# A change to a kernel

A Trainium2 kernel in Tile for eight cores. Each change is traced through the code before it is run; then its result is given, and at the end why.

## The inputs

From the reference program:

~~~python
D_MODEL = 1024
BATCH = 1
SEQ = 256
DEPTH = 2
D_MIX = D_MODEL
D_RG = D_MIX // 2
RG_BLOCKS = 8
RG_BLOCK_W = D_RG // RG_BLOCKS
CONV_W = 4
RG_C = 8.0
GLA_HEADS = 4
GLA_VD = D_MIX - D_RG
GLA_KD = GLA_VD // 2
GLA_DK = GLA_KD // GLA_HEADS
GLA_DV = GLA_VD // GLA_HEADS
GLA_RANK = 16
GLA_TAU = 16.0
GLA_CHUNK = 64
D_IN = 2 * D_RG + 2 * GLA_KD + 2 * GLA_VD + GLA_RANK
D_FF = 2816
N_EXPERTS = 8
TOP_K = 2
N_DENSE = (DEPTH + 1) // 2
N_MOE = DEPTH // 2
EPS = 1e-6
kernel_name = "hybrid_rglru_gla_moe_adaln_trunk"
_drawn_inputs = setup_float32
def setup_float32(seed: int = 0) -> dict:
    key = jax.random.key(0)
    ks = jax.random.split(key, 32)
    def nrm(k, shape, scale):
        return scale * jax.random.normal(k, shape, jnp.float32)
    a0 = jax.random.uniform(ks[13], (DEPTH, D_RG), jnp.float32, 0.9, 0.999)
    a_root = a0 ** (1.0 / RG_C)
    rg_lambda = jnp.log(a_root) - jnp.log1p(-a_root)
    return {
        "x": nrm(ks[0], (BATCH, SEQ, D_MODEL), 1.0),
        "c": nrm(ks[1], (BATCH, D_MODEL), 1.0),
        "ada_w": nrm(ks[2], (DEPTH, D_MODEL, 6 * D_MODEL), 0.5 * D_MODEL ** -0.5),
        "ada_b": nrm(ks[3], (DEPTH, 6 * D_MODEL), 0.01),
        "norm_mix_g": 1.0 + nrm(ks[4], (DEPTH, D_MODEL), 0.05),
        "norm_ffn_g": 1.0 + nrm(ks[5], (DEPTH, D_MODEL), 0.05),
        "w_in": nrm(ks[6], (DEPTH, D_MODEL, D_IN), D_MODEL ** -0.5),
        "rg_conv_w": nrm(ks[7], (DEPTH, CONV_W, D_RG), CONV_W ** -0.5),
        "rg_conv_b": nrm(ks[8], (DEPTH, D_RG), 0.01),
        "rg_wa": nrm(ks[9], (DEPTH, RG_BLOCKS, RG_BLOCK_W, RG_BLOCK_W), RG_BLOCK_W ** -0.5),
        "rg_ba": nrm(ks[10], (DEPTH, D_RG), 0.01),
        "rg_wx": nrm(ks[11], (DEPTH, RG_BLOCKS, RG_BLOCK_W, RG_BLOCK_W), RG_BLOCK_W ** -0.5),
        "rg_bx": nrm(ks[12], (DEPTH, D_RG), 0.01),
        "rg_lambda": rg_lambda,
        "gla_wg2": nrm(ks[14], (DEPTH, GLA_RANK, GLA_KD), GLA_RANK ** -0.5),
        "gla_bg": nrm(ks[15], (DEPTH, GLA_KD), 0.1),
        "gla_norm_g": 1.0 + nrm(ks[16], (DEPTH, GLA_DV), 0.05),
        "w_out": nrm(ks[17], (DEPTH, D_MIX, D_MODEL), D_MIX ** -0.5),
        "ffn_w1": nrm(ks[18], (N_DENSE, D_MODEL, D_FF), D_MODEL ** -0.5),
        "ffn_w3": nrm(ks[19], (N_DENSE, D_MODEL, D_FF), D_MODEL ** -0.5),
        "ffn_w2": nrm(ks[20], (N_DENSE, D_FF, D_MODEL), D_FF ** -0.5),
        "router_w": nrm(ks[21], (N_MOE, D_MODEL, N_EXPERTS), D_MODEL ** -0.5),
        "moe_w1": nrm(ks[22], (N_MOE, N_EXPERTS, D_MODEL, D_FF), D_MODEL ** -0.5),
        "moe_w3": nrm(ks[23], (N_MOE, N_EXPERTS, D_MODEL, D_FF), D_MODEL ** -0.5),
        "moe_w2": nrm(ks[24], (N_MOE, N_EXPERTS, D_FF, D_MODEL), D_FF ** -0.5),
        "final_g": 1.0 + nrm(ks[25], (D_MODEL,), 0.05),
    }
def setup_float32(seed=0):
    import zlib
    import numpy as np
    out = dict(_drawn_inputs(seed))
    spreads = {}
    factors = {'rg_conv_b': 4.403, 'rg_ba': 64.0, 'rg_bx': 44.518, 'gla_bg': 3.915, 'gla_norm_g': 3.926}
    for name, (base, spread) in spreads.items():
        noise = np.random.default_rng([zlib.crc32(name.encode()), seed]).standard_normal(out[name].shape)
        drawn = base * np.exp(spread * noise) if base else spread * noise
        out[name] = __import__('jax').numpy.asarray(drawn.astype(out[name].dtype))
    for name, factor in factors.items():
        out[name] = (out[name] * factor).astype(out[name].dtype)
    return out
def setup_inputs():
    return {k: jnp.asarray(v).astype(jnp.bfloat16) for k, v in setup_float32(0).items()}
~~~

## The kernel

This version passes the check below.

~~~python
import ml_dtypes
import numpy as np
from concourse import mybir
import concourse.bass as bass
BF = mybir.dt.bfloat16
F32 = mybir.dt.float32
I32 = mybir.dt.int32
U8 = mybir.dt.uint8
ACT = mybir.ActivationFunctionType
ALU = mybir.AluOpType
AX = mybir.AxisListType
G8 = [list(range(8))]
ALL = ("core_a", "core_b", "hbm")
EPS = 1e-6
SET_LN_EXP = 6
SET_SILU = 18
def input_shard_spec():
    return {
        "c": (None, ALL),
        "ada_w": (None, ALL, None),
        "rg_conv_w": (None, None, ALL),
        "rg_conv_b": (None, ALL),
        "rg_wa": (None, ALL, None, None),
        "rg_ba": (None, ALL),
        "rg_wx": (None, ALL, None, None),
        "rg_bx": (None, ALL),
        "rg_lambda": (None, ALL),
        "gla_wg2": (None, None, ("core_a", "core_b")),
        "gla_bg": (None, ("core_a", "core_b")),
        "gla_norm_g": (None, "hbm"),
        "ffn_w1": (None, None, ALL),
        "ffn_w3": (None, None, ALL),
        "ffn_w2": (None, ALL, None),
        "moe_w1": (None, ("core_a", "core_b"), None, "hbm"),
        "moe_w3": (None, ("core_a", "core_b"), None, "hbm"),
        "moe_w2": (None, ("core_a", "core_b"), "hbm", None),
    }
def kernel(tc, ins, outs):
    nc = tc.nc
    out = outs[0]
    V, S, T, P, SP = nc.vector, nc.scalar, nc.tensor, nc.gpsimd, nc.sync
    DATA = mybir.DependencyReason.DATA
    def after(i, j, cls=mybir.DependencyClass.NoSync):
        tc.add_manual_dep(i.ins, j.ins.name, mybir.DependencyInfo(cls, DATA), reason="order")
    group = []
    def table(i):
        ld = S.add_instruction(mybir.InstLoadActFuncSet(
            act_func_set_id=i, name=nc.get_next_instruction_name(), engine=mybir.EngineType.Activation))
        for g in group:
            after(ld, g)
        group[:] = [ld]
    def act(o, i, func, **k):
        ins_ = S.activation(o, i, func, **k)
        if func in (ACT.Exp, ACT.Ln, ACT.Silu):
            after(ins_, group[0])
            group.append(ins_)
        return ins_
    table(SET_LN_EXP)
    bulk = []
    def load(o, i, ahead=3):
        d_ = SP.dma_start(out=o, in_=i)
        if len(bulk) >= ahead:
            after(d_, bulk[-ahead], mybir.DependencyClass.Sync)
        bulk.append(d_)
    jj, ii = np.meshgrid(np.arange(128), np.arange(128), indexing="ij")
    tri = (jj < ii).astype(np.float32)
    iota = np.repeat(np.arange(256, dtype=np.float32)[None, :], 128, axis=0)
    idc = nc.inline_tensor(np.eye(128, dtype=np.float32), "ident_c")
    tic = nc.inline_tensor(np.concatenate([tri, iota], axis=1).astype(ml_dtypes.bfloat16), "tri_iota_c")
    msk = ((jj <= ii) & (jj // 64 == ii // 64)).astype(np.uint8)
    mskc = nc.inline_tensor(np.concatenate([msk, msk], axis=1), "mask_c")
    oh = np.zeros((8, 128, 16), np.float32)
    for p in range(8):
        for e in range(2):
            oh[p, :, e * 8 + 2 * (p // 2) + e] = 1.0
    ohc = nc.inline_tensor(oh, "onehot_c")
    colc = np.zeros((128, 8), np.float32)
    colc[:64, 0], colc[64:, 0] = -8.0, -40.0
    colc[:64, 1], colc[64:, 1] = 1.5957691216057308, 1.0
    colc[:64, 2], colc[64:, 2] = 1.5957691216057308 * 0.044715, 0.0
    colc[:64, 3], colc[64:, 4] = 1.0, 1.0
    colc[:, 5] = EPS
    colcc = nc.inline_tensor(colc, "cols_c")
    pid = SP.partition_id()
    head = pid // 2
    with (
        tc.sbuf_pool(name="cst", bufs=1) as cst,
        tc.sbuf_pool(name="wts", bufs=1) as wts,
        tc.sbuf_pool(name="act", bufs=1) as acp,
        tc.sbuf_pool(name="rot", bufs=2) as rot,
        tc.psum_pool(name="pers", bufs=1) as pers,
        tc.psum_pool(name="ps", bufs=4) as psp,
    ):
        def psf():
            return psp.tile([128, 512], F32, tag="ps", name="psf")
        def psb():
            return psp.tile([128, 1024], BF, tag="ps", name="psb")
        bank = [pers.tile([128, 512], F32, name=f"bank{i}") for i in range(4)]
        cT = cst.tile([128, 1], BF, name="cT")
        SP.dma_start(out=cT[:], in_=ins["c"].rearrange("o p -> p o"))
        adaw = [[None] * 3 for _ in range(2)]
        for l in range(2):
            for q in range(3):
                adaw[l][q] = wts.tile([128, 2048], BF, tag=f"A{l}{q}", name=f"adaw{l}{q}")
        SP.dma_start(out=adaw[0][0][:], in_=ins["ada_w"][0, :, 0:2048])
        xt = acp.tile([128, 2, 1024], BF, tag="E0", name="xt")
        for i in range(2):
            S.dma_start(out=xt[:, i, :], in_=ins["x"][0, i * 128:(i + 1) * 128, :])
        idf = cst.tile([128, 128], F32, name="idf")
        P.dma_start(out=idf[:], in_=idc[:, :])
        col = cst.tile([128, 8], F32, name="col")
        P.dma_start(out=col[:], in_=colcc[:, :])
        xo = acp.tile([32, 1024], BF, tag="rc0", name="xo")
        SP.dma_start(out=xo[:], in_=ins["x"][0, bass.ds(pid * 32, 32), :])
        AB = cst.tile([96, 128], BF, name="AB")
        S.dma_start(out=AB[:], in_=ins["ada_b"].rearrange("l (j p) -> (l j) p", p=128))
        NR = cst.tile([40, 128], BF, name="NR")
        S.dma_start(out=NR[0:16, :], in_=ins["norm_mix_g"].rearrange("l (k p) -> (l k) p", p=128))
        S.dma_start(out=NR[16:32, :], in_=ins["norm_ffn_g"].rearrange("l (k p) -> (l k) p", p=128))
        S.dma_start(out=NR[32:40, :], in_=ins["final_g"].rearrange("(k p) -> k p", p=128))
        VR = cst.tile([32, 128], BF, name="VR")
        P.memset(VR[:], 0.0)
        WM = [cst.tile([64, 192], BF, name=f"WM{l}") for l in range(2)]
        wg2 = [cst.tile([16, 64], BF, name=f"wg2{l}") for l in range(2)]
        P.dma_start(out=VR[2:4, 0:64], in_=ins["rg_bx"][:, :])
        P.dma_start(out=VR[2:4, 64:128], in_=ins["rg_ba"][:, :])
        P.dma_start(out=VR[4:6, 0:64], in_=ins["rg_conv_b"][:, :])
        P.dma_start(out=VR[6:14, 0:64], in_=ins["rg_conv_w"].rearrange("l t c -> (l t) c"))
        P.dma_start(out=VR[14:16, 0:64], in_=ins["gla_bg"][:, :])
        P.dma_start(out=VR[0:2, 0:64], in_=ins["rg_lambda"][:, :])
        P.dma_start(out=VR[16:18, 64:128], in_=ins["gla_norm_g"][:, :])
        for l in range(2):
            P.dma_start(out=wg2[l][:], in_=ins["gla_wg2"][l])
            P.dma_start(out=WM[l][:, 0:64], in_=ins["rg_wx"][l, 0])
            P.dma_start(out=WM[l][:, 64:128], in_=ins["rg_wa"][l, 0])
        mask = cst.tile([128, 256], U8, name="mask")
        P.dma_start(out=mask[:], in_=mskc[:, :])
        rw = cst.tile([128, 8, 8], BF, name="rw")
        P.dma_start(out=rw[:], in_=ins["router_w"][0].rearrange("(k p) e -> p k e", p=128))
        win, wout, wfr = [None] * 2, [None] * 2, [None] * 2
        def load_win(l):
            w = wts.tile([128, 8, 512], BF, tag=f"win{l}", name=f"win{l}")
            wf = cst.tile([128, 8, 16], BF, name=f"wf{l}")
            src = ins["w_in"][l].rearrange("(k p) c -> p k c", p=128)
            load(wf[:], src[:, :, 2560:2576])
            cols = [
                (64, pid * 64, 64),
                (128, 512 + pid * 64, 64),
                (192, 2048 + pid * 64, 64),
                (256, 1024 + head * 64, 64),
                (320, 1280 + head * 64, 64),
                (384, 1536 + pid * 64, 64),
                (448, 1536 + head * 128 + (head * 2 + 1 - pid) * 64, 64),
            ]
            for o, c0, n in cols:
                load(w[:, :, o:o + n], src[:, :, bass.ds(c0, n)])
            win[l], wfr[l] = w, wf
        def load_wout(l):
            wo = wts.tile([128, 1024], BF, tag=f"wout{l}", name=f"wout{l}")
            load(wo[0:64, :], ins["w_out"][l, bass.ds(pid * 64, 64), :])
            load(wo[64:128, :], ins["w_out"][l, bass.ds(512 + pid * 64, 64), :])
            wout[l] = wo
        load_win(0)
        for q in (1, 2):
            load(adaw[0][q][:], ins["ada_w"][0, :, q * 2048:(q + 1) * 2048])
        load_wout(0)
        w1s = wts.tile([128, 2816], BF, tag="F1", name="w1s")
        w3s = wts.tile([128, 2816], BF, tag="F3", name="w3s")
        w2s = wts.tile([128, 3072], BF, tag="F2", name="w2s")
        w1v, w3v = (t[:].rearrange("p (k c) -> p k c", k=8) for t in (w1s, w3s))
        w2v = w2s[:].rearrange("p (m c) -> p m c", m=3)
        load(w1v, ins["ffn_w1"][0].rearrange("(k p) c -> p k c", p=128))
        load(w3v, ins["ffn_w3"][0].rearrange("(k p) c -> p k c", p=128))
        load(w2v[:, 0:2, :], ins["ffn_w2"][0, 0:256, :].rearrange("(m p) c -> p m c", p=128))
        load(w2v[0:96, 2, :], ins["ffn_w2"][0, 256:352, :])
        for q in range(3):
            load(adaw[1][q][:], ins["ada_w"][1, :, q * 2048:(q + 1) * 2048])
        load_win(1)
        load_wout(1)
        ohs = cst.tile([128, 16], F32, name="ohs")
        load(ohs[:], ohc[bass.ds(pid, 1), :, :].rearrange("o p e -> (o p) e"))
        mw1 = [[None] * 8 for _ in range(2)]
        mw3 = [[None] * 8 for _ in range(2)]
        mw2 = [None] * 22
        def load_moe13(e, k):
            for nm, d in (("moe_w1", mw1), ("moe_w3", mw3)):
                t = wts.tile([128, 1408], BF, name=f"{nm}{e}{k}")
                load(t[:], ins[nm][0, e, k * 128:(k + 1) * 128, :])
                d[e][k] = t[:]
        w2src = ins["moe_w2"][0].rearrange("e (m p) c -> p (e m) c", p=128)
        def load_moe2(u0, n, tag, width):
            t = wts.tile([128, width], BF, tag=tag, name=f"mw2_{u0}")
            v = t[:, 0:n * 1024].rearrange("p (m c) -> p m c", c=1024)
            if u0 < 11 < u0 + n:
                a = 11 - u0
                load(v[:, 0:a, :], ins["moe_w2"][0, 0, u0 * 128:1408, :].rearrange("(m p) c -> p m c", p=128))
                load(v[:, a:n, :], ins["moe_w2"][0, 1, 0:(n - a) * 128, :].rearrange("(m p) c -> p m c", p=128))
            else:
                e, r0 = u0 // 11, (u0 % 11) * 128
                load(v, ins["moe_w2"][0, e, r0:r0 + n * 128, :].rearrange("(m p) c -> p m c", p=128))
            for i in range(n):
                mw2[u0 + i] = v[:, i, :]
        idb = cst.tile([128, 128], BF, name="idb")
        V.tensor_copy(idb[:], idf[:])
        id8 = cst.tile([96, 96], BF, name="id8")
        V.tensor_scalar(id8[:], idf[0:96, 0:96], 0.125, None, ALU.mult)
        ones = cst.tile([128, 128], BF, name="ones")
        P.memset(ones[:], 1.0)
        ti = cst.tile([128, 384], BF, name="ti")
        P.dma_start(out=ti[:], in_=tic[:, :])
        trib, iotab = ti[:, 0:128], ti[:, 128:384]
        for i in range(4):
            V.memset(bank[i][:], 0.0)
        rx = acp.tile([64, 260], BF, name="rx")
        P.memset(rx[:], 0.0)
        sT = acp.tile([128, 256], BF, name="sT")
        P.memset(sT[:], 0.0)
        La = acp.tile([64, 256], F32, name="La")
        P.memset(La[:], 0.0)
        cs = cst.tile([128, 4], F32, name="cs")
        V.tensor_scalar(cs[:, 3:4], cT[:], -40.0, None, ALU.max)
        act(cs[:, 0:1], cs[:, 3:4], ACT.Exp, scale=-1.0)
        V.tensor_scalar(cs[:, 1:2], cs[:, 0:1], 1.0, None, ALU.add)
        V.reciprocal(cs[:, 2:3], cs[:, 1:2])
        cact = cst.tile([128, 1], BF, name="cact")
        V.tensor_mul(cact[:], cs[:, 2:3], cs[:, 3:4])
        def exchange(o, i, **k):
            with tc.collective(replica_groups=G8, shared_outs=[o], sems=1) as cc:
                (r,) = cc.sems
                inc = cc.remote_dma_broadcast_einops(o, i, remote_sem=r, **k)
                cc.wait_inc(r, inc, acquire=[o])
        mods = [cst.tile([128, 48], F32, name=f"mod{l}") for l in range(2)]
        def mod_part(l, q0, q1, tag):
            n = (q1 - q0) * 16
            pm = psf()
            T.matmul(pm[:, 0:n], AB[:], id8[:, l * 48 + q0 * 16:l * 48 + q1 * 16], start=True, stop=False, skip_group_check=True)
            for q in range(q0, q1):
                for j in range(16):
                    cidx = (q - q0) * 16 + j
                    T.matmul(pm[:, cidx:cidx + 1], adaw[l][q][:, j * 128:(j + 1) * 128], cact[:], start=False, stop=True, skip_group_check=True)
            mp = cst.tile([128, n], F32, name=f"mp{tag}")
            V.tensor_copy(mp[:], pm[:, 0:n])
            mr = cst.tile([128, 8, 48], F32, tag="mr", name=f"mr{tag}")
            mv = mr[:].rearrange("p r f -> p (r f)")[:, 0:8 * n].rearrange("p (r f) -> p r f", r=8)
            exchange(mv, mp[:], repeat="R p f -> S p R f")
            V.tensor_reduce(mods[l][:, q0 * 16:q1 * 16], mv.rearrange("p r f -> p f r"), AX.X, ALU.add)
        Am = [cst.tile([128, 8], F32, name=f"Am{l}") for l in range(2)]
        Af = [cst.tile([128, 8], F32, name=f"Af{l}") for l in range(2)]
        ng = cst.tile([128, 72], F32, name="ng")
        vt = ng[:, 40:72]
        def mkA(dst, l, m, goff):
            V.scalar_tensor_tensor(dst[:], mods[l][:, m * 8:(m + 1) * 8], 1.0, ng[:, goff:goff + 8], ALU.add, ALU.mult)
        mod_part(0, 0, 1, "a")
        pt = psb()
        T.transpose(pt[:, 0:40], NR[:, :], idb[0:40, 0:40])
        V.tensor_copy(ng[:, 0:40], pt[:, 0:40])
        mkA(Am[0], 0, 1, 0)
        epst = col[:, 5:6]
        xn = acp.tile([128, 2, 1024], BF, tag="E1", name="xn")
        ssx = cst.tile([128, 8], F32, name="ssx")
        for i in range(2):
            act(xn[:, i, :], xt[:, i, :], ACT.Square, accum_out=ssx[:, i:i + 1])
        act(ssx[:, 2:4], ssx[:, 0:2], ACT.Ln, bias=epst, scale=1.0 / 1024)
        act(ssx[:, 4:6], ssx[:, 2:4], ACT.Exp, scale=-0.5)
        for i in range(2):
            V.tensor_scalar(xn[:, i, :], xt[:, i, :], ssx[:, 4 + i:5 + i], None, ALU.mult)
        hT = acp.tile([128, 8, 256], BF, tag="E2", name="hT0")
        for g in range(2):
            pk = psb()
            for u in range(4):
                for i in range(2):
                    T.transpose(pk[:, u * 256 + i * 128:u * 256 + (i + 1) * 128], xn[:, i, (g * 4 + u) * 128:(g * 4 + u + 1) * 128], idb[:])
            for u in range(4):
                k = g * 4 + u
                if k % 2 == 0:
                    V.tensor_scalar(hT[:, k, :], pk[:, u * 256:(u + 1) * 256], Am[0][:, k:k + 1], mods[0][:, k:k + 1], ALU.mult, ALU.add)
                else:
                    act(hT[:, k, :], pk[:, u * 256:(u + 1) * 256], ACT.Identity, bias=mods[0][:, k:k + 1], scale=Am[0][:, k:k + 1])
        def fold_f(l):
            pw = psb()
            for k in range(8):
                T.transpose(pw[0:16, k * 128:(k + 1) * 128], wfr[l][:, k, :], idb[:])
            wt_ = acp.tile([16, 1024], BF, tag="rc1", name="wft")
            V.tensor_copy(wt_[:], pw[0:16, :])
            pf = psf()
            for k in range(8):
                T.matmul(pf[:, k * 64:(k + 1) * 64], wt_[:, k * 128:(k + 1) * 128], wg2[l][:], start=True, stop=True)
            act(win[l][:, :, 0:64], pf[:].rearrange("p (k c) -> p k c", k=8), ACT.Copy)
        fold_f(0)
        pt2 = psb()
        T.transpose(pt2[:, 0:32], VR[:, :], idb[0:32, 0:32])
        V.tensor_copy(vt, pt2[:, 0:32])
        V.memset(ng[0:64, 56:58], 1.0)
        WT, bri, cneg = [], [], []
        def small(l):
            P.tensor_copy(WM[l][:, 128:192], idf[0:64, 0:64])
            wt = cst.tile([64, 4, 192], BF, name=f"WT{l}")
            for t in range(4):
                P.tensor_scalar(wt[:, t, :], WM[l][:], vt[0:64, 6 + l * 4 + t:7 + l * 4 + t], None, ALU.mult)
            WT.append(wt)
            cbb = cst.tile([64, 1], BF, name=f"cbb{l}")
            V.tensor_copy(cbb[:], vt[0:64, 4 + l:5 + l])
            pb = psf()
            T.matmul(pb[:, 0:1], WM[l][:, 0:128], cbb[:], start=True, stop=True)
            b = cst.tile([128, 1], F32, name=f"bri{l}")
            V.tensor_tensor(b[:], pb[:, 0:1], vt[:, 2 + l:3 + l], ALU.add)
            bri.append(b)
            y = cst.tile([64, 6], F32, name=f"sp{l}")
            lam = vt[0:64, l:l + 1]
            act(y[:, 0:1], lam, ACT.Abs)
            act(y[:, 1:2], y[:, 0:1], ACT.Exp, scale=-1.0)
            act(y[:, 2:3], y[:, 1:2], ACT.Ln, bias=1.0)
            V.tensor_scalar(y[:, 3:4], lam, -1.0, 0.0, ALU.mult, ALU.max)
            V.tensor_tensor(y[:, 4:5], y[:, 3:4], y[:, 2:3], ALU.add)
            cn = cst.tile([64, 2], F32, name=f"cneg{l}")
            V.tensor_scalar(cn[:, 0:1], y[:, 4:5], -8.0, None, ALU.mult)
            V.tensor_scalar(cn[:, 1:2], y[:, 4:5], -16.0, None, ALU.mult)
            cneg.append(cn)
        small(0)
        xT = acp.tile([128, 8, 32], F32, name="xT")
        po = psb()
        for k in range(8):
            T.transpose(po[:, k * 32:(k + 1) * 32], xo[:, k * 128:(k + 1) * 128], idb[0:32, 0:32])
        V.tensor_copy(xT[:].rearrange("p k t -> p (k t)"), po[:, 0:256])
        def b3(ap, n):
            return ap.unsqueeze(2).to_broadcast([ap.shape[0], ap.shape[1], n])
        def t256(tag, p=128, dt=F32):
            return acp.tile([128, 256 if dt == F32 else 512], dt, tag=tag, name=tag)
        def mixer(l, rhs, tok, between=None):
            w = win[l]
            z1, z3, z2, zv = bank
            for z, o in ((z1, 0), (z3, 128), (z2, 256)):
                for k in range(8):
                    T.matmul(z[:, 0:256], w[:, k, o:o + 128], rhs(k), start=k == 0, stop=k == 7)
                if o == 0:
                    V.tensor_copy(rx[:, 3:259], z1[64:128, 0:256])
            bg = vt[0:64, 14 + l:15 + l]
            t1, t2, bs = (t256(f"m{i}") for i in range(3))
            t1, t2 = t1[0:64, :], t2[0:64, :]
            act(t1, z1[0:64, 0:256], ACT.Abs, bias=bg)
            V.tensor_scalar(t2, z1[0:64, 0:256], bg, 0.0, ALU.add, ALU.min)
            act(t1, t1, ACT.Exp, scale=-1.0)
            act(t1, t1, ACT.Ln, bias=1.0)
            bs = bs[0:64, :]
            V.tensor_tensor_scan(bs, t2, t1, 0.0, ALU.add, ALU.subtract)
            bs4 = bs.rearrange("p (c t) -> p c t", t=64)
            pri, pu = psf(), psf()
            for t in range(4):
                T.matmul(pri[:, 0:256], WT[l][:, t, 0:128], rx[:, t:t + 256], start=t == 0, stop=t == 3)
            for t in range(4):
                T.matmul(pu[0:64, 0:256], WT[l][:, t, 128:192], rx[:, t:t + 256], start=t == 0, stop=t == 3)
            if tok is not None:
                for i in range(2):
                    for k in range(8):
                        T.matmul(zv[:, i * 128:(i + 1) * 128], tok(k, i), w[:, k, 384:512], start=k == 0, stop=k == 7)
            else:
                for k in range(8):
                    T.matmul(zv[:, 0:256], w[:, k, 384:512], rhs(k), start=k == 0, stop=k == 7)
            if between is not None:
                between()
            d, e1, e2 = (t256(f"m{i}")[0:64, :] for i in range(3, 6))
            V.tensor_tensor(d.rearrange("p (c t) -> p c t", t=64), bs4, bs4[:, :, 31:32].to_broadcast([64, 4, 64]), ALU.subtract)
            act(e2, d, ACT.Exp, scale=-1.0 / 16)
            act(e1, d, ACT.Exp, scale=1.0 / 16)
            qk = acp.tile([64, 2, 256], BF, name="qk")
            kl, ql = qk[:, 0, :], qk[:, 1, :]
            V.tensor_tensor(kl, z2[64:128, 0:256], e2, ALU.mult)
            V.scalar_tensor_tensor(ql, z2[0:64, 0:256], 0.125, e1, ALU.mult, ALU.mult)
            sc = acp.tile([64, 6], F32, name="sc")
            V.tensor_tensor(sc[:, 0:3], bs4[:, 1:4, 31], bs4[:, 0:3, 31], ALU.subtract)
            act(sc[:, 3:6], sc[:, 0:3], ACT.Exp, scale=1.0 / 16)
            sx = t256("m6")
            V.tensor_scalar(sx[:], pri[:, 0:256], bri[l][:], -40.0, ALU.add, ALU.max)
            act(sx[:], sx[:], ACT.Exp, scale=-1.0)
            act(sx[:], sx[:], ACT.Ln, bias=1.0)
            r, a = (t256(f"m{i}")[0:64, :] for i in (0, 1))
            act(r, sx[64:128, :], ACT.Exp, scale=-1.0)
            act(a, r, ACT.Exp, scale=cneg[l][:, 0:1])
            act(r, r, ACT.Exp, scale=cneg[l][:, 1:2])
            V.tensor_scalar(r, r, 0.99999994, None, ALU.min)
            act(La[:, 1:256], r[:, 1:256], ACT.Ln, scale=-1.0, bias=1.0)
            V.scalar_tensor_tensor(r, La[:], 0.5, sx[0:64, :], ALU.mult, ALU.subtract)
            act(r, r, ACT.Exp)
            V.scalar_tensor_tensor(r, pu[0:64, 0:256], vt[0:64, 4 + l:5 + l], r, ALU.add, ALU.mult)
            hh = t256("m3")[0:64, :]
            V.tensor_tensor_scan(hh, a, r, 0.0, ALU.mult, ALU.add)
            xc, gq = t256("m7"), t256("m8")
            V.tensor_scalar(xc[:], z3[:, 0:256], col[:, 0:1], None, ALU.max)
            P.tensor_tensor(gq[:], xc[:], xc[:], ALU.mult)
            P.tensor_scalar(gq[:], gq[:], col[:, 2:3], col[:, 1:2], ALU.mult, ALU.add)
            P.tensor_tensor(gq[:], gq[:], xc[:], ALU.mult)
            act(gq[:], gq[:], ACT.Exp, scale=-1.0)
            act(gq[:], gq[:], ACT.Ln, bias=1.0)
            act(gq[:], gq[:], ACT.Exp, scale=-1.0)
            V.scalar_tensor_tensor(gq[:], gq[:], vt[:, 16 + l:17 + l], xc[:], ALU.mult, ALU.mult)
            v = acp.tile([128, 256], BF, name="v")
            if tok is not None:
                V.tensor_copy(v[:], zv[:, 0:256])
            else:
                vf = acp.tile([128, 256], BF, tag="vf", name="vf")
                act(vf[:], zv[:, 0:256], ACT.Copy)
                pv = psb()
                for i in range(2):
                    T.transpose(pv[:, i * 128:(i + 1) * 128], vf[:, i * 128:(i + 1) * 128], idb[:])
                V.tensor_copy(v[:], pv[:, 0:256])
            pk = psb()
            for i in range(2):
                T.transpose(pk[:, i * 64:(i + 1) * 64], kl[:, i * 128:(i + 1) * 128], idb[0:64, 0:64])
            kT = acp.tile([128, 2, 2, 64], BF, name="kT")
            V.tensor_tensor(
                kT[:],
                pk[:, 0:128].rearrange("p (i d) -> p i d", i=2).unsqueeze(2).to_broadcast([128, 2, 2, 64]),
                col[:, 3:5].unsqueeze(1).unsqueeze(3).to_broadcast([128, 2, 2, 64]), ALU.mult)
            pss = psf()
            for i in range(2):
                T.matmul(pss[:, i * 128:(i + 1) * 128], kl[:, i * 128:(i + 1) * 128], ql[:, i * 128:(i + 1) * 128], start=True, stop=True)
            U = psf()
            for n in range(3):
                T.matmul(U[0:64, n * 128:(n + 1) * 128], kT[:, n // 2, n % 2, :], v[:, (n // 2) * 128:(n // 2 + 1) * 128], start=True, stop=True)
            V.copy_predicated(sT[:], mask[:], pss[:, 0:256])
            R = acp.tile([64, 3, 128], BF, name="R")
            V.tensor_scalar(R[:, 0, :], U[0:64, 0:128], sc[:, 3:4], None, ALU.mult)
            St = acp.tile([64, 2, 128], F32, tag="m9", name="St")
            V.tensor_scalar(St[:, 0, :], U[0:64, 0:128], sc[:, 3:4], None, ALU.mult)
            U1 = acp.tile([64, 2, 128], F32, tag="m10", name="U1")
            V.tensor_tensor(U1[:, 0, :], St[:, 0, :], U[0:64, 128:256], ALU.add)
            V.tensor_scalar(R[:, 1, :], U1[:, 0, :], sc[:, 4:5], None, ALU.mult)
            V.scalar_tensor_tensor(U1[:, 1, :], U1[:, 0, :], sc[:, 4:5], U[0:64, 256:384], ALU.mult, ALU.add)
            V.tensor_scalar(R[:, 2, :], U1[:, 1, :], sc[:, 5:6], None, ALU.mult)
            oT = psf()
            for i in range(2):
                T.matmul(oT[:, i * 128:(i + 1) * 128], v[:, i * 128:(i + 1) * 128], sT[:, i * 128:(i + 1) * 128], start=True, stop=False, skip_group_check=True)
                for n in ((1,), (2, 3))[i]:
                    T.matmul(oT[:, n * 64:(n + 1) * 64], R[:, n - 1, :], ql[:, n * 64:(n + 1) * 64], start=False, stop=True, skip_group_check=True)
            osq = acp.tile([128, 256], BF, tag="vf", name="osq")
            act(osq[:], oT[:, 0:256], ACT.Square)
            pn = psf()
            T.matmul(pn[:, 0:256], ones[:], osq[:], start=True, stop=True)
            V.tensor_tensor(gq[64:128, :], oT[0:64, 0:256], gq[64:128, :], ALU.mult)
            rs = t256("m4")[64:128, :]
            act(rs, pn[64:128, 0:256], ACT.Ln, bias=epst[64:128, :], scale=1.0 / 128)
            act(rs, rs, ACT.Exp, scale=-0.5)
            mix = acp.tile([128, 256], BF, name="mix")
            V.tensor_tensor(mix[0:64, :], hh, gq[0:64, :], ALU.mult)
            V.tensor_tensor(mix[64:128, :], gq[64:128, :], rs, ALU.mult)
            return mix
        class Reduce:
            def __init__(self):
                self.snd = [rot.tile([128, 8, 4, 32], BF, name="snd") for _ in range(2)]
                self.prs = [None, None]
            def put(self, g, pt_, perm=False):
                h, o = g // 2, (g % 2) * 2
                dst = self.snd[h][:, :, o:o + 2, :].rearrange("p s k t -> p k s t")
                src = pt_[:, 0:512].rearrange("p (k s t) -> p k s t", k=2, s=8)
                if g % 2 == 0:
                    V.tensor_copy(dst, src)
                else:
                    act(dst, src, ACT.Copy)
            def go(self, h):
                rcv = acp.tile([128, 8, 128], BF, tag=f"rc{h}", name=f"rcv{h}")
                exchange(rcv[:], self.snd[h][:].rearrange("p s k t -> p s (k t)"), rearrange="R p S f -> S p R f")
                pr = psf()
                for r in range(8):
                    T.matmul(pr[:, 0:128], idb[:], rcv[:, r, :], start=r == 0, stop=r == 7)
                self.prs[h] = pr
        def resid_norm(rd, gt, A):
            xs = acp.tile([128, 8, 32], BF, name="xs")
            xa = acp.tile([128, 8, 32], F32, name="xa")
            pn = psf()
            for h in range(2):
                k4 = slice(h * 4, h * 4 + 4)
                tm = rot.tile([128, 4, 32], F32, name="tm")
                V.tensor_tensor(tm[:], rd.prs[h][:, 0:128].rearrange("p (k t) -> p k t", k=4), b3(gt[:, k4], 32), ALU.mult)
                V.tensor_tensor(xT[:, k4, :], xT[:, k4, :], tm[:], ALU.add)
                act(xs[:, k4, :], xT[:, k4, :], ACT.Square)
                V.tensor_tensor(xa[:, k4, :], xT[:, k4, :], b3(A[:, k4], 32), ALU.mult)
                for k in range(h * 4, h * 4 + 4):
                    T.matmul(pn[:, 0:32], ones[:], xs[:, k, :], start=k == 0, stop=k == 7)
            rs = rot.tile([128, 32], F32, name="rsn")
            act(rs[:], pn[:, 0:32], ACT.Ln, bias=epst, scale=1.0 / 1024)
            act(rs[:], rs[:], ACT.Exp, scale=-0.5)
            return xa, rs
        def mul_rs(dst, xa, rs, h):
            k4 = slice(h * 4, h * 4 + 4)
            V.tensor_tensor(dst, xa[:, k4, :], rs[:].unsqueeze(1).to_broadcast([128, 4, 32]), ALU.mult)
        def norm_gather(l, xa, rs, sh, tag):
            ev = acp.tile([128, 2, 8, 4, 32], BF, tag=tag, name="ev")
            h = acp.tile([128, 2, 4, 32], BF, tag="hs", name="hsend")
            for f in range(2):
                k4 = slice(f * 4, f * 4 + 4)
                mul_rs(xa[:, k4, :], xa, rs, f)
                V.tensor_tensor(h[:, f], xa[:, k4, :], b3(sh[:, k4], 32), ALU.add)
                exchange(ev[:, f].rearrange("p r k t -> p r (k t)"), h[:, f].rearrange("p k t -> p (k t)"), repeat="R p f -> S p R f")
            return lambda k: ev[:, k // 4, :, k % 4, :]
        def wout_partial(l, mix):
            rd = Reduce()
            for g in range(4):
                pt_ = psf()
                for u in range(2):
                    k = g * 2 + u
                    T.matmul(pt_[:, u * 256:(u + 1) * 256], wout[l][:, k * 128:(k + 1) * 128], mix[:], start=True, stop=True)
                rd.put(g, pt_)
                if g % 2:
                    rd.go(g // 2)
            return rd
        def early():
            mod_part(0, 1, 3, "b")
            mkA(Af[0], 0, 4, 16)
        mix = mixer(0, lambda k: hT[:, k, :], lambda k, i: hT[:, k, i * 128:(i + 1) * 128], early)
        rd = wout_partial(0, mix)
        for e in range(2):
            for k in range(8):
                load_moe13(e, k)
        mod_part(1, 0, 3, "c")
        mkA(Am[1], 1, 1, 8)
        mkA(Af[1], 1, 4, 24)
        fold_f(1)
        small(1)
        load_moe2(0, 4, "win0", 4096)
        u = 4
        for l in range(2):
            for q in range(3):
                load_moe2(u, 2, f"A{l}{q}", 2048)
                u += 2
        xa, rs = resid_norm(rd, mods[0][:, 16:24], Af[0])
        evk = norm_gather(0, xa, rs, mods[0][:, 24:32], "E0")
        table(SET_SILU)
        fa = acp.tile([128, 3, 256], BF, name="fa")
        for m, (o, n) in enumerate(((0, 128), (128, 128), (256, 96))):
            pa = psf()
            for j, wv in enumerate((w1v, w3v)):
                for k in range(8):
                    T.matmul(pa[0:n, j * 256:(j + 1) * 256], wv[:, k, o:o + n], evk(k), start=k == 0, stop=k == 7)
            ft = rot.tile([128, 256], F32, tag="r1k", name="ft")
            act(ft[0:n, :], pa[0:n, 0:256], ACT.Silu)
            V.tensor_tensor(fa[0:n, m, :], ft[0:n, :], pa[0:n, 256:512], ALU.mult)
        table(SET_LN_EXP)
        rd = Reduce()
        for g in range(4):
            pt_ = psf()
            for u_ in range(2):
                kk = g * 2 + u_
                for m, n in enumerate((128, 128, 96)):
                    T.matmul(pt_[:, u_ * 256:(u_ + 1) * 256], w2v[0:n, m, kk * 128:(kk + 1) * 128], fa[0:n, m, :], start=m == 0, stop=m == 2)
            rd.put(g, pt_)
            if g % 2:
                rd.go(g // 2)
        load_moe2(16, 2, "F1", 2816)
        load_moe2(18, 2, "F3", 2816)
        load_moe2(20, 2, "F2", 3072)
        xa, rs = resid_norm(rd, mods[0][:, 40:48], Am[1])
        evk1 = norm_gather(1, xa, rs, mods[1][:, 0:8], "E1")
        mix = mixer(1, evk1, None)
        rd = wout_partial(1, mix)
        xa, rs = resid_norm(rd, mods[1][:, 16:24], Af[1])
        rwf = cst.tile([128, 8, 8], F32, name="rwf")
        P.tensor_copy(rwf[:], rw[:])
        h2b = acp.tile([128, 8, 32], BF, tag="hs", name="h2b")
        pl = psf()
        pt_ = psb()
        pay = acp.tile([32, 1032], BF, tag="rc0", name="pay")
        for f in range(2):
            k4 = slice(f * 4, f * 4 + 4)
            mul_rs(xa[:, k4, :], xa, rs, f)
            V.tensor_tensor(xa[:, k4, :], xa[:, k4, :], b3(mods[1][:, 24 + f * 4:28 + f * 4], 32), ALU.add)
            P.tensor_copy(h2b[:, k4, :], xa[:, k4, :])
            for k in range(f * 4, f * 4 + 4):
                T.matmul(pl[0:32, 0:8], xa[:, k, :], rwf[:, k, :], start=k == 0, stop=k == 7)
        for f in range(2):
            for k in range(f * 4, f * 4 + 4):
                T.transpose(pt_[0:32, k * 128:(k + 1) * 128], h2b[:, k, :], idb[:])
            act(pay[:, f * 512:(f + 1) * 512], pt_[0:32, f * 512:(f + 1) * 512], ACT.Copy)
        lg = acp.tile([32, 64], F32, name="lg")
        V.tensor_copy(lg[:, 0:8], pl[0:32, 0:8])
        V.max(lg[:, 8:16], lg[:, 0:8])
        V.tensor_scalar(lg[:, 16:17], lg[:, 8:9], -1.0, None, ALU.mult)
        act(lg[:, 24:32], lg[:, 0:8], ACT.Exp, bias=lg[:, 16:17])
        act(lg[:, 17:18], lg[:, 9:10], ACT.Exp, bias=lg[:, 16:17])
        V.tensor_scalar(lg[:, 18:19], lg[:, 17:18], 1.0, None, ALU.add)
        V.reciprocal(lg[:, 19:20], lg[:, 18:19])
        V.tensor_scalar(lg[:, 32:40], lg[:, 0:8], lg[:, 9:10], lg[:, 19:20], ALU.is_ge, ALU.mult)
        V.tensor_tensor(pay[:, 1024:1032], lg[:, 32:40], lg[:, 24:32], ALU.mult)
        table(SET_SILU)
        hg = acp.tile([128, 2, 1032], BF, tag="E0", name="hg")
        exchange(hg[:], pay[:], repeat="R (a j) f -> S (R a) j f", sizes={"j": 2})
        gs = acp.tile([128, 2, 2, 8], F32, name="gs")
        V.tensor_tensor(gs[:], hg[:, :, 1024:1032].unsqueeze(2).to_broadcast([128, 2, 2, 8]),
                        ohs[:].rearrange("p (e f) -> p e f", e=2).unsqueeze(1).to_broadcast([128, 2, 2, 8]), ALU.mult)
        gt = acp.tile([128, 2, 2], F32, name="gt")
        V.tensor_reduce(gt[:], gs[:], AX.X, ALU.add)
        sel = acp.tile([128, 2, 2], F32, name="sel")
        V.tensor_scalar(sel[:], gt[:], 0.0, None, ALU.is_gt)
        selb = acp.tile([128, 2, 2], BF, name="selb")
        V.tensor_copy(selb[:], sel[:])
        pp = psf()
        T.matmul(pp[:, 4:6], ones[:], selb[:, 0, :], start=True, stop=False, skip_group_check=True)
        T.matmul(pp[:, 4:6], ones[:], selb[:, 1, :], start=False, stop=True, skip_group_check=True)
        T.matmul(pp[:, 0:2], trib, selb[:, 0, :], start=False, stop=True, skip_group_check=True)
        T.matmul(pp[:, 2:4], ones[:], selb[:, 0, :], start=False, stop=False, skip_group_check=True)
        T.matmul(pp[:, 2:4], trib, selb[:, 1, :], start=False, stop=True, skip_group_check=True)
        cnt = acp.tile([1, 2], I32, name="cnt")
        V.tensor_scalar(cnt[:], pp[0:1, 4:6], 1.0, None, ALU.max)
        pos = acp.tile([128, 2, 2], F32, name="pos")
        V.tensor_copy(pos[:].rearrange("p a b -> p (a b)"), pp[:, 0:4])
        G = wts.tile([128, 2, 2, 256], BF, tag="wout0", name="G")
        for e in range(2):
            for j in range(2):
                V.tensor_scalar(G[:, j, e, :], iotab, pos[:, j, e:e + 1], sel[:, j, e:e + 1], ALU.is_equal, ALU.mult)
        sr = [T.shape_register(e) for e in range(2)]
        for e in range(2):
            n = T.value_load(cnt[0:1, e:e + 1], min_val=1, max_val=256)
            T.move_shape([sr[e]], [[(1, n)]])
        def dmm(e, o, lhsT, rhs, **k):
            T.matmul(o.shape_from_register(sr[e]), lhsT, rhs.shape_from_register(sr[e]), **k)
        xg = [acp.tile([128, 512], BF, tag=f"m{k}", name=f"xg{k}") for k in range(8)]
        for k in range(8):
            b = bank[k % 4]
            for e in range(2):
                for j in range(2):
                    dmm(e, b[:, e * 256:(e + 1) * 256], hg[:, j, k * 128:(k + 1) * 128], G[:, j, e, :], start=j == 0, stop=j == 1)
            if k % 2 == 0:
                V.tensor_copy(xg[k][:], b[:])
            else:
                act(xg[k][:], b[:], ACT.Copy)
        Gw = wts.tile([128, 2, 2, 256], BF, tag="wout1", name="Gw")
        for e in range(2):
            for j in range(2):
                P.tensor_scalar(Gw[:, j, e, :], iotab, pos[:, j, e:e + 1], gt[:, j, e:e + 1], ALU.is_equal, ALU.mult)
        GT = acp.tile([128, 4, 256], BF, tag="rc1", name="GT")
        ma_ = wts.tile([128, 8, 2, 256], BF, tag="win1", name="ma")
        ma = [ma_[:, m] for m in range(8)] + [acp.tile([128, 2, 256], BF, tag=f"m{m}", name=f"ma{m}")[:] for m in (8, 9, 10)]
        it = 0
        for e in range(2):
            for m in range(11):
                b = bank[it % 4]
                it += 1
                for j, w in enumerate((mw1, mw3)):
                    for k in range(8):
                        dmm(e, b[:, j * 256:(j + 1) * 256], w[e][k][:, m * 128:(m + 1) * 128], xg[k][:, e * 256:(e + 1) * 256], start=k == 0, stop=k == 7)
                ft = rot.tile([128, 256], F32, tag="r1k", name="ft")
                act(ft[:], b[:, 0:256], ACT.Silu)
                V.tensor_tensor(ma[m][:, e, :], ft[:], b[:, 256:512], ALU.mult)
            pg = psb()
            for s in range(2):
                for j in range(2):
                    T.transpose(pg[:, s * 256 + j * 128:s * 256 + (j + 1) * 128], Gw[:, j, e, s * 128:(s + 1) * 128], idb[:])
            V.tensor_copy(GT[:, e * 2:e * 2 + 2, :].rearrange("p s (a j) -> p s j a", j=2),
                          pg[:, 0:512].rearrange("p (s j a) -> p s j a", s=2, j=2))
        table(SET_LN_EXP)
        rd = Reduce()
        pt_ = None
        for k in range(8):
            b = bank[k % 4]
            for e in range(2):
                for m in range(11):
                    dmm(e, b[:, e * 256:(e + 1) * 256], mw2[e * 11 + m][:, k * 128:(k + 1) * 128], ma[m][:, e, :], start=m == 0, stop=m == 10)
            y = rot.tile([128, 512], BF, tag="r1k", name="y")
            act(y[:], b[:], ACT.Copy)
            py = psb()
            for s in range(4):
                T.transpose(py[:, s * 128:(s + 1) * 128], y[:, s * 128:(s + 1) * 128], idb[:])
            ys = rot.tile([128, 512], BF, name="ys")
            V.tensor_copy(ys[:], py[:, 0:512])
            if k % 2 == 0:
                pt_ = psf()
            for s in range(4):
                T.matmul(pt_[:, (k % 2) * 256:(k % 2 + 1) * 256], ys[:, s * 128:(s + 1) * 128], GT[:, s, :], start=s == 0, stop=s == 3)
            if k % 2:
                rd.put(k // 2, pt_)
                if k % 4 == 3:
                    rd.go(k // 4)
        xa, rs = resid_norm(rd, mods[1][:, 40:48], ng[:, 32:40])
        fin = acp.tile([128, 8, 32], BF, name="fin")
        pfn = psb()
        fo = acp.tile([32, 1024], BF, tag="rc0", name="fo")
        for f in range(2):
            mul_rs(fin[:, f * 4:f * 4 + 4, :], xa, rs, f)
            for k in range(f * 4, f * 4 + 4):
                T.transpose(pfn[0:32, k * 128:(k + 1) * 128], fin[:, k, :], idb[:])
            if f == 0:
                V.tensor_copy(fo[:, 0:512], pfn[0:32, 0:512])
            else:
                act(fo[:, 512:1024], pfn[0:32, 512:1024], ACT.Copy)
        fe = acp.tile([128, 2, 1024], BF, tag="E2", name="fe")
        exchange(fe[:], fo[:], repeat="R (a j) f -> S (R a) j f", sizes={"j": 2})
        SP.dma_start(out=out[0].rearrange("(p j) f -> p j f", j=2), in_=fe[:])
~~~

## The check

Each version is built for the chip and then run in the instruction-level simulator with its race detector on. The run must end, and the outputs must be finite and agree with the reference within bounds. A version can fail by a data race, a semaphore race, a deadlock, NaN or inf, wrong values, a read of memory that it has not written, or a refusal by the build. The simulator fills memory that was never written with NaN and refuses most reads of bytes that still belong to an earlier tile. Tile gives a tile its slot at its first write; tiles of one tag take their slots in the order in which the code first writes them, while other ready work may be reordered; a deadlock over slots is found when the kernel is built. The race detector takes semaphore waits and drains, with what follows from them, as order. Queue order serves between TensorE's matmuls and transposes, except in the row-tile case below; on another engine it does not order a compute instruction's write after an earlier compute instruction's read, whatever the distance. It also counts as data races, when nothing orders them, two engines on one PSUM bank and 32-partition quadrant, reads included; two matmuls from different row tiles of one tiling mode into one bank and quadrant; and two Pool instructions in which different Q7 cores both read or both write the same 16 partitions, the cores being counted from each operand's start partition. A wait on an engine's compute instruction covers its earlier compute instructions. Most reads of SBUF or PSUM bytes last written under another tensor's name are refused, padding included.

## Change 1, to the kernel above

~~~diff
--- before.py
+++ after.py
@@ -448,6 +448,7 @@
             def __init__(self):
                 self.snd = [rot.tile([128, 8, 4, 32], BF, name="snd") for _ in range(2)]
                 self.prs = [None, None]
+                self.rcv = [None, None]
             def put(self, g, pt_, perm=False):
                 h, o = g // 2, (g % 2) * 2
                 dst = self.snd[h][:, :, o:o + 2, :].rearrange("p s k t -> p k s t")
@@ -456,13 +457,17 @@
                     V.tensor_copy(dst, src)
                 else:
                     act(dst, src, ACT.Copy)
-            def go(self, h):
-                rcv = acp.tile([128, 8, 128], BF, tag=f"rc{h}", name=f"rcv{h}")
-                exchange(rcv[:], self.snd[h][:].rearrange("p s k t -> p s (k t)"), rearrange="R p S f -> S p R f")
+            def send(self, h):
+                self.rcv[h] = acp.tile([128, 8, 128], BF, tag=f"rc{h}", name=f"rcv{h}")
+                exchange(self.rcv[h][:], self.snd[h][:].rearrange("p s k t -> p s (k t)"), rearrange="R p S f -> S p R f")
+            def sum(self, h):
                 pr = psf()
                 for r in range(8):
-                    T.matmul(pr[:, 0:128], idb[:], rcv[:, r, :], start=r == 0, stop=r == 7)
+                    T.matmul(pr[:, 0:128], idb[:], self.rcv[h][:, r, :], start=r == 0, stop=r == 7)
                 self.prs[h] = pr
+            def go(self, h):
+                self.send(h)
+                self.sum(h)
         def resid_norm(rd, gt, A):
             xs = acp.tile([128, 8, 32], BF, name="xs")
             xa = acp.tile([128, 8, 32], F32, name="xa")
@@ -626,7 +631,7 @@
         for e in range(2):
             for j in range(2):
                 P.tensor_scalar(Gw[:, j, e, :], iotab, pos[:, j, e:e + 1], gt[:, j, e:e + 1], ALU.is_equal, ALU.mult)
-        GT = acp.tile([128, 4, 256], BF, tag="rc1", name="GT")
+        GT = acp.tile([128, 4, 256], BF, name="GT")
         ma_ = wts.tile([128, 8, 2, 256], BF, tag="win1", name="ma")
         ma = [ma_[:, m] for m in range(8)] + [acp.tile([128, 2, 256], BF, tag=f"m{m}", name=f"ma{m}")[:] for m in (8, 9, 10)]
         it = 0
@@ -648,27 +653,41 @@
                           pg[:, 0:512].rearrange("p (s j a) -> p s j a", s=2, j=2))
         table(SET_LN_EXP)
         rd = Reduce()
-        pt_ = None
-        for k in range(8):
+        ys_, py_, y_, pts = {}, {}, {}, {}
+        def down(k):
             b = bank[k % 4]
             for e in range(2):
                 for m in range(11):
                     dmm(e, b[:, e * 256:(e + 1) * 256], mw2[e * 11 + m][:, k * 128:(k + 1) * 128], ma[m][:, e, :], start=m == 0, stop=m == 10)
-            y = rot.tile([128, 512], BF, tag="r1k", name="y")
-            act(y[:], b[:], ACT.Copy)
+            y_[k] = rot.tile([128, 512], BF, tag="r1k", name="y")
+            act(y_[k][:], b[:], ACT.Copy)
+        def turn(k):
             py = psb()
             for s in range(4):
-                T.transpose(py[:, s * 128:(s + 1) * 128], y[:, s * 128:(s + 1) * 128], idb[:])
-            ys = rot.tile([128, 512], BF, name="ys")
-            V.tensor_copy(ys[:], py[:, 0:512])
+                T.transpose(py[:, s * 128:(s + 1) * 128], y_[k][:, s * 128:(s + 1) * 128], idb[:])
+            ys_[k] = rot.tile([128, 512], BF, name="ys")
+            V.tensor_copy(ys_[k][:], py[:, 0:512])
+        def scatter(k):
             if k % 2 == 0:
-                pt_ = psf()
+                pts[k // 2] = psf()
+            p_ = pts[k // 2]
             for s in range(4):
-                T.matmul(pt_[:, (k % 2) * 256:(k % 2 + 1) * 256], ys[:, s * 128:(s + 1) * 128], GT[:, s, :], start=s == 0, stop=s == 3)
+                T.matmul(p_[:, (k % 2) * 256:(k % 2 + 1) * 256], ys_[k][:, s * 128:(s + 1) * 128], GT[:, s, :], start=s == 0, stop=s == 3)
             if k % 2:
-                rd.put(k // 2, pt_)
+                rd.put(k // 2, p_)
                 if k % 4 == 3:
-                    rd.go(k // 4)
+                    rd.send(k // 4)
+        ET = mybir.EngineType
+        with tc.manual_schedule(engines={ET.PE, ET.Activation, ET.DVE}):
+            for s_ in range(10):
+                if s_ < 8:
+                    down(s_)
+                if 0 <= s_ - 1 < 8:
+                    turn(s_ - 1)
+                if 0 <= s_ - 2 < 8:
+                    scatter(s_ - 2)
+            rd.sum(0)
+            rd.sum(1)
         xa, rs = resid_norm(rd, mods[1][:, 40:48], ng[:, 32:40])
         fin = acp.tile([128, 8, 32], BF, name="fin")
         pfn = psb()
~~~

### Trace

1. Hunks in order.
- Hunk 1 adds `self.rcv = [None, None]`, a Python list only.
- Hunk 2 splits `go` into `send` (tag `rc{h}` tile plus `exchange`) and `sum` (one `psf()` and eight matmuls). `go` calls both.
- Hunk 3 moves `GT` from tag `rc1` to a default tag of its own in `acp`. Its shape is [128, 4, 256] BF.
- Hunk 4 splits the last loop into `down`, `turn` and `scatter`, skewed over ten trips inside `tc.manual_schedule` for PE, Activation and DVE. Both `sum` calls move to the end. It touches `bank[0..3]`, tag `ps` (4 slots), `r1k` (2), `ys` (2), `snd`, `rc0` and `rc1`.

2. Hunks 1 and 2: is `rcv` read before it is written? `send(h)` stores the tile and the exchange lands in it, with `cc.wait_inc(r, inc, acquire=[o])`. `sum(h)` then reads `self.rcv[h][:, r, :]` under the same tile name. The earlier users (`wout_partial` and the dense FFN) call `go`, which is the old body in the old order. This closes on `self.send(h)` followed by `self.sum(h)`.

3. `down`, trips by hand. Trip 0: PE fills `bank[0]`, and ACT copies it to `y_[0]`. Trip 4: PE writes `bank[0]` again and must follow ACT's copy for `y_[0]`, which came four trips earlier on ACT. Trip 7 uses `bank[3]`. The matmuls and the copy are tracked accesses of the same tile, so Tile inserts the wait. The copy reads all 512 columns, while the shape register may write fewer. The banks were set by `V.memset(bank[i][:], 0.0)` and later hold finite MoE products, and the unused columns meet zeros in `GT`. No NaN or unwritten read arises.

4. Tag `r1k`: can the fixed order deadlock? `y_[s]` needs the slot of `y_[s-2]`, whose last reader is `turn(s-2)` in trip s-1. In trip 2, `y_[2]` waits for `turn(0)`, which PE ran in trip 1. In trip 7, `y_[7]` waits for `turn(5)`, run in trip 6. The last `ft` of the expert loop is released by its `V.tensor_tensor`, which comes before the block. No cycle forms.

5. Tag `ys`: `ys_[s-1]` is written in trip s and needs `scatter(s-3)`, which PE ran in trip s-1. In trip 3, `ys_[2]` needs `scatter(0)`, run in trip 2. In trip 8, `ys_[7]` needs `scatter(5)`, run in trip 7. Every release precedes its claim.

6. Tag `ps`, four slots, in first-write order: py0, py1, pts0, py2, py3, pts1, py4, py5, pts2, py6, py7, pts3, pr0, pr1. A fifth tile needs a slot that an earlier one has freed.
- py3 (trip 4) reuses py0, freed by DVE in trip 1.
- py4 (trip 5) can reuse pts0 at the latest, freed by `rd.put(0)` on DVE in trip 3.
- pts2 (trip 6) follows py3 and pts1. pts1 is read by ACT in `put(1)` in trip 5.
- pr0 and pr1 come after pts3 and are held into `resid_norm`, which adds `pn`. `pfn` is the fourth.

The two `sum` calls lie after all scatters, so PE does not wait on the network between down projections. There is no deadlock here.

7. `put` in the block: trip 3 does g=0 on DVE and trip 5 does g=1 on ACT, then `send(0)`. Trip 7 does g=2, and trip 9 does g=3 with `send(1)`. `snd` has two slots, both released by the dense FFN's exchanges. Which engine the exchange's instructions occupy is in unprinted helper code. If it used ACT or DVE, the order would still run forward, since nothing earlier depends on it.

8. Does `table(SET_LN_EXP)` still fit? It precedes the block and is ordered after the group's Silu calls. The block's ACT work is `ACT.Copy`, which the Trainium skill's ScalarE page lists as filler in every set. That is harmless.

9. Operand legality: all calls in the new functions keep their operands. `y_[k]`, `ys_[k]` and `pts[k // 2]` are written one trip before they are read, or in the same trip. Row tiles are full, 128 by 128, so no row-tile clash arises in a bank.

10. Hunk 3: does the added 2048 bytes per partition fit? Every tag holds its slots for the whole kernel, so the tags are added up, padded to 32 bytes.

`wts`:
- `A` tags: 6×4096 = 24576.
- `win0` and `win1`: 16384.
- `wout0` and `wout1`: 4096.
- `F1`, `F3` and `F2`: 5632+5632+6144 = 17408.
- Expert weights: 32×2816 = 90112.

The sum is 152576.

`rot`, two slots each: snd 4096, tm 1024, rsn 256, r1k 2048, ys 2048. The sum is 9472.

`cst`:
- cT 32, idf 512, col 32, AB 256, NR 256, VR 256, WM 768, wg2 256, mask 256, rw 128, wf 512, ohs 64: 3328.
- idb 256, id8 192, ones 256, ti 768, cs 32, cact 32, mods 384, mp 384, mr 1536: 3840.
- Am and Af 128, ng 288, ssx 32, WT 3072, cbb 64, bri 64, sp 64, cneg 64, rwf 256: 4032.

The sum is 11200.

`acp` before the change:
- E0 4128 (from `hg`), E1 4096, E2 4096, rc0 2080 (from `pay`), rc1 2048: 16448.
- rx 544, sT 512, La 1024, xT 1024, m0 to m10 11264: 14368.
- qk 1024, sc 32, v 512, vf 512, kT 512, R 768, mix 512, xs 512, xa 1024, hs 512, fa 1536: 7456.
- lg 256, gs 128, gt, sel, selb, cnt and pos 160, fin 512: 1056.

The sum is 39328.

11. The total before is 152576 + 9472 + 11200 + 39328 = 212576. The Trainium skill's SBUF page gives 224 KiB active less 16 KiB of descriptor scratch, about 208 KiB, which is 212992 bytes. The passing kernel fits with 416 bytes left. `rc1` keeps its 2048 bytes for `wft` and `rcv1`, so the new `GT` tag adds a full 4×256×2 = 2048. The total after is 214624, which is 1632 over.

12. Could padding account for the excess? Padding in the list is mostly 8 to 30 bytes on small tiles, roughly 450 bytes in all. Without any of it the sum still stays above 212992 by more than 1 KiB. No other hunk shrinks a tag: `r1k` and `ys` keep their sizes and `bufs=2`.

13. Weighing: the skewed loop traces cleanly through banks, rotating slots and PSUM slots, and the receive tiles are written before the sums. The space total is the only fault found, and it is independent of schedule and met while the pools are laid out, before any run. What remains uncertain is the exact usable limit, quoted as approximate. The forecast is a build that refuses the kernel because `GT` no longer shares `rc1` and SBUF has no room for it.

Verdict before the run: the build refuses it (chance of passing: 13 in 100).

### Result

The version was refused by the build.

~~~text
ValueError: Not enough space for pool "rot" with 9.25 kb per partition, max_allocated=0 in MemoryType.SB. There was 7.5 kb per partition left
Pool allocated at kernel.py:108
~~~

## Trying a fix

Steps 10 and 11 found it: `GT`'s own tag adds 2048 bytes. The message says `rot` needs 9.25 kb, step 10's 9472 bytes, against 7.5 kb left: 1.75 kb short. `GT` needs an existing tag; `E1`, idle after `mixer(1, evk1, None)`, keeps it off `rc1`.

~~~diff
--- before.py
+++ after.py
@@ -632,5 +632,5 @@
             for j in range(2):
                 P.tensor_scalar(Gw[:, j, e, :], iotab, pos[:, j, e:e + 1], gt[:, j, e:e + 1], ALU.is_equal, ALU.mult)
-        GT = acp.tile([128, 4, 256], BF, name="GT")
+        GT = acp.tile([128, 4, 256], BF, tag="E1", name="GT")
         ma_ = wts.tile([128, 8, 2, 256], BF, tag="win1", name="ma")
         ma = [ma_[:, m] for m in range(8)] + [acp.tile([128, 2, 256], BF, tag=f"m{m}", name=f"ma{m}")[:] for m in (8, 9, 10)]
~~~

`E1` already holds 4096 bytes for `xn` and `ev`, so the space total returns to the passing kernel's. The second `ev` is last read by `mixer(1, ...)`, well before `GT` is first written, and nothing takes `E1` later, so no slot cycle arises. The remaining risk is a fault the refusal hid: the exchanges inside `tc.manual_schedule`, or an order its fixed queues cannot meet. The traced slots and banks argue against one. Chance of passing: 83 in 100.

The patched version passed the check.

The pass confirms that `GT` in `E1` frees enough space, and that the skewed loop and its exchanges meet the check; the patched version was not run on a chip. The patch cures the fault. It gives up only `GT`'s private slot, and no part of the skew. Returning `GT` to `tag="rc1"` would also take the 2048 bytes back, but no run here combined that with the skewed loop.

## Why change 1 failed

Every tag in a `bufs=1` pool keeps its slot, sized to its largest tile, until the pool closes, here at the end of the kernel. A new tag placed without `offset=` therefore costs its full size in its pool, while a tile no larger than an existing tag's slot costs nothing under that tag. Before the change, `GT` shared `rc1` with `wft` and `rcv1`, each also 2048 bytes, so it cost nothing. The rule comes from Tile's slot sizing; the Trainium skill's SBUF page gives about 208 KiB usable.

On a chip. The build refuses this version, so no program exists and nothing reaches a chip.

The trace in hindsight. The trace's forecast and its cause were right: steps 10 and 11 decided it. The pools other than `rot` recount to 205152 bytes after the change; a 212992 limit would leave 7840, against 7680 printed. The printed code does not account for those 160 bytes. By the message, step 11's 416 bytes left and 1632 over are 256 and 1792; the forecast stands either way.

Step 7, "both released by the dense FFN's exchanges", is false: the last users of `snd` before the block are those of `wout_partial(1, mix)`. Step 12, "roughly 450 bytes in all", recounts to 400; its conclusion holds, 1232 bytes over without padding.

Step 7 left the exchange's engines to unprinted code. The refusal says nothing of the skew; the patched version's pass settles the doubts over slots, order and deadlock for that version.

To carry over. When a tile is moved from a shared tag to one of its own in a nearly full SBUF, add up all pools in bytes, since the old tag keeps its slot, sized to the largest tile left in it. The pool named in the refusal need not be the one that grew.
